# A change to a kernel

A Trainium2 kernel in raw Bass. Each change is traced through the code before it is run; then its result is given, and at the end why.

## The inputs

From the reference program:

~~~python
D_MODEL = 1024
BATCH = 1
SEQ = 512
DEPTH = 2
GRID_W = 64
CTX_LEN = 256
N_MIXERS = 4
F32 = jnp.float32
RMS_EPS = 1e-6
L2_EPS = 1e-6
ROPE_BASE = 10000.0
NA_HEADS = 16
NA_HEAD_DIM = D_MODEL // NA_HEADS
NA_WIN_ROWS = 8
NA_WIN_COLS = 16
GDN_HEADS = 8
GDN_HEAD_DIM = D_MODEL // GDN_HEADS
GDN_WIDTH = GDN_HEADS * GDN_HEAD_DIM
GDN_CONV = 3
GDN_CHUNK = 64
DIFF_HEADS = 8
DIFF_HEAD_DIM = D_MODEL // (2 * DIFF_HEADS)
DIFF_Q_BLOCK = 128
HY_ORDER = 2
HY_CONV = 3
HY_EMB_DIM = 33
HY_FILTER_WIDTH = 64
HY_MAX_DECAY = math.log(1e-2) / 0.3
HY_MIN_DECAY = math.log(1e-2) / 1.5
FFN_DIM = 2816
MOE_EXPERTS = 8
MOE_TOP_K = 2
MOE_FFN_DIM = 1408
kernel_name = 'hybrid_latent_diffusion_block'
~~~

The reference program's inputs, by name, type and shape:

~~~text
x: float32 [1, 512, 1024]
c: float32 [1, 1024]
ctx: float32 [1, 256, 1024]
c_ctx: float32 [1024]
ada_w: float32 [2, 1024, 6144]
ada_b: float32 [2, 6144]
norm_g: float32 [2, 2, 1024]
na_w_qkv: float32 [1024, 3072]
na_q_norm: float32 [64]
na_k_norm: float32 [64]
na_rpb: float32 [16, 15, 31]
na_w_o: float32 [1024, 1024]
gdn_w_qkv: float32 [1024, 3072]
gdn_conv: float32 [3, 3072]
gdn_w_gate: float32 [1024, 1024]
gdn_w_beta: float32 [2, 1024, 8]
gdn_w_decay: float32 [2, 1024, 8]
gdn_a_log: float32 [2, 8]
gdn_dt_bias: float32 [2, 8]
gdn_out_norm: float32 [128]
gdn_w_o: float32 [1024, 1024]
diff_w_qkv: float32 [1024, 3072]
diff_q_norm: float32 [64]
diff_k_norm: float32 [64]
diff_lambda: float32 [4, 64]
diff_out_norm: float32 [128]
diff_w_o: float32 [1024, 1024]
hy_w_in: float32 [1024, 3072]
hy_conv: float32 [3, 3072]
hy_filt_w1: float32 [33, 64]
hy_filt_b1: float32 [64]
hy_filt_freq: float32 [2, 64]
hy_filt_w2: float32 [64, 64]
hy_filt_b2: float32 [64]
hy_filt_w3: float32 [64, 4096]
hy_filt_b3: float32 [4096]
hy_skip: float32 [2, 1024]
hy_w_o: float32 [1024, 1024]
ffn_w_in: float32 [1, 1024, 5632]
ffn_w_out: float32 [1, 2816, 1024]
moe_router: float32 [1, 1024, 8]
moe_w_in: float32 [1, 8, 1024, 2816]
moe_w_out: float32 [1, 8, 1408, 1024]
~~~

## The kernel

This version passes the check below. Parts that the changes do not touch are left out, as marked.

~~~python
from contextlib import ExitStack
import numpy as np
import concourse.bass as bass
from concourse import mybir
F32 = mybir.dt.float32
U32 = mybir.dt.uint32
ALU = mybir.AluOpType
ACT = mybir.ActivationFunctionType
AX = mybir.AxisListType
P = 128
D = 1024
KD = D // P
CTX, LAT = 256, 512
TOK = CTX + LAT
GRID_R, GRID_C = 8, 64
BANK = 512
EPS = 1e-6
SLOT = 4096
SLOTS = 4
NA_HEADS, NA_HD = 16, 64
NA_PAIRS = NA_HEADS // 2
WIN_R, WIN_C = 8, 16
DR = 2 * WIN_R - 1
DC = 2 * WIN_C - 1
BIAS_DC = 2 * DC + 1
BIAS_RUN = 48 * DR
WIN = 256
# ... lines 28 to 30 left out
MASKED = -1e30
FFN = 2816
EXPERTS = 8
EFF = 1408
# ... lines 35 to 43 stand in the diff
C_BLK = C_CUMB + P
C_BEFORE = C_BLK + P
C_LEVF = C_BEFORE + P
C_LEVB = C_LEVF + 6 * CH
C_CUM64F = C_LEVB + 6 * CH
C_CUM64B = C_CUM64F + CH
C_STRICTF = C_CUM64B + CH
C_STRICTB = C_STRICTF + CH
# ... lines 52 to 69 stand in the diff
        c0 = np.clip(qcol - WIN_C // 2, 0, GRID_C - WIN_C)[:, None]
        kcol = start + np.arange(32)[None, :]
        c[:, C_WMASK + 32 * v:C_WMASK + 32 * v + 32] = np.where((kcol >= c0) & (kcol < c0 + WIN_C), 0.0, MASKED)
    c[:, C_CUMF:C_CUMF + P] = same & (row <= col)
    c[:, C_CUMB:C_CUMB + P] = same & (row >= col)
# ... lines 75 to 93 left out
S_C = 0
S_ADAB = S_C + 2 * KD
# ... lines 96 to 104 left out
def small_inputs(x):
    def groups(a):
# ... lines 107 to 112 left out
    parts = [
# ... lines 114 to 127 left out
    t[:, DC - 15:DC + 16, :] = rpb.transpose(0, 2, 1)[:, ::-1, ::-1]
    return np.concatenate([t.reshape(-1), np.zeros(BIAS_RUN, rpb.dtype)])
class Core:
    pass
# ... lines 132 to 140 stand in the diff
    m.ht = sb("hidden", KD * TOK)
    m.ring = sb("weight_ring", SLOTS * SLOT)
    m.work = sb("work", 19500)
    m.const = sb("constants", C_ALL)
    m.small = sb("small_inputs", S_ALL)
    m.mod = sb("modulation", 2 * 48 * 2)
    m.moda = sb("modulation_scale", 2 * 2 * KD * 2)
# ... lines 148 to 154 stand in the diff
    m.MOD = m.mod[:, :].rearrange("p (l c k v) -> p l c k v", l=2, c=6, k=KD)
    m.MODA = m.moda[:, :].rearrange("p (l n k v) -> p l n k v", l=2, n=2, k=KD)
    return m
def cut(m, at, cols):
    return m.work[:, at:at + cols]
def const(m, at, cols=P):
    return m.const[:, at:at + cols]
def semaphores(m, phase, names):
    return [m.ctx.enter_context(m.nc.semaphore(f"{phase}_{n}")) for n in names.split()]
def slot(m, n):
    return m.ring[:, n * SLOT:(n + 1) * SLOT]
ADA_EARLY = BANK // P
def modulation_scale(m, l, norm):
# ... lines 168 to 321 stand in the diff
        m.sq_base = [0, 0]
    sems = m.sq_sems + m.sq_base
    m.sq_base = [m.sq_base[0] + KD, m.sq_base[1] + KD - 2]
    return sems
def collect_squares(m, pool, sems, e, first=0):
    squared, collected, squared_0, collected_0 = sems
    pool.wait_ge(squared, squared_0 + e + 1)
    if e > 1:
        pool.wait_ge(collected, collected_0 + e - 1)
# ... lines 331 to 349 stand in the diff
            def _(sp):
                ahead(sp)
        @block.tensor
        def _(pe):
            for t in tiles:
                for src in (m.sq_sum, m.sq):
                    mm = nc.tensor.matmul(m.psum[0][:, t:t + 1], src[:, t * P:(t + 1) * P], const(m, C_MEAN, 1), start=(src is m.sq_sum),
                                          stop=(src is m.sq))
            mm.then_inc(summed, 1)
            pe.wait_ge(inverted, inverted_0 + 1)
            for b, (t0, t1, _) in enumerate(parts):
                for t in range(t0 // P, t1 // P):
                    mm = nc.tensor.matmul(m.psum[1 + b][:, t * P - t0:(t + 1) * P - t0], rs[:, t:t + 1].to_broadcast([P, P]), const(m, C_IDENT),
                                          start=True, stop=True)
                mm.then_inc(spread, 1)
        @block.scalar
        def _(act):
            nc.scalar.activation(warm, const(m, C_EPS, 1), ACT.Sqrt).then_inc(root, 1)
            act.wait_ge(summed, summed_0 + 1)
            nc.scalar.activation(rs[:, first // P:], m.psum[0][:, first // P:TOK // P], ACT.Sqrt, bias=const(m, C_EPS, 1)).then_inc(root, 1)
            for k in range(KD):
                for b, (t0, t1, v) in enumerate(parts):
                    act.wait_ge(scaled, scaled_0 + k * n + b + 1)
                    nc.scalar.activation(m.H[:, k, t0:t1], m.H[:, k, t0:t1], ACT.Identity, bias=m.MOD[:, layer, 3 * norm, k, v:v + 1],
                                         scale=m.MODA[:, layer, norm, k, v:v + 1]).then_inc(hidden, 1)
        @block.vector
        def _(dve):
            dve.wait_ge(root, root_0 + 2)
            nc.vector.reciprocal(rs[:, first // P:], rs[:, first // P:]).then_inc(inverted, 1)
            for k in range(KD):
                for b, (t0, t1, _) in enumerate(parts):
                    dve.wait_ge(spread, spread_0 + b + 1)
                    nc.vector.tensor_tensor(m.H[:, k, t0:t1], m.X[:, k, t0:t1], m.psum[1 + b][:, 0:t1 - t0], ALU.mult).then_inc(scaled, 1)
# ... lines 383 to 390 left out
def load_attention_bias(m, sp, pair):
    for h in range(2):
        src = bass.AP(tensor=m.dram["bias"].tensor, offset=(pair * 2 + h) * (BIAS_DC * DR), ap=[[DR, 16], [1, 8], [1, BIAS_RUN]])
        sp.dma_start(attention_bias(m)[:, h, :], src).then_inc(m.na_bias_in, 16)
def attention_ahead(m):
    m.na_w_in = semaphores(m, "na", "w_in0 w_in1")
    m.na_bias_in, = semaphores(m, "na", "bias_in")
    def ahead(sp):
        for u in range(2):
            load_attention_weights(m, sp, u, u)
        load_attention_bias(m, sp, 0)
    return ahead
# ... lines 403 to 413 stand in the diff
    def area(cols):
        at[0] += cols
        assert at[0] <= 19500 - 2 * BIAS_RUN
        return cut(m, at[0] - cols, cols)
# ... lines 418 to 422 left out
    sq = area(2 * P)
    ss, rstd = (area(6 * 4).rearrange("p (t g) -> p t g", t=6) for _ in range(2))
    table = attention_bias(m)
    bm = area(2 * 6 * WIN).rearrange("p (u h v n) -> p u h v n", u=2, h=2, v=3)
    S = area(4 * BANK).rearrange("p (s h n) -> p s h n", s=2, h=2)
# ... lines 428 to 430 left out
    ident = const(m, C_IDENT)
    adaw = dram["ada_w"].rearrange("l (k p) n -> l p k n", p=P)
    ORDER = (4, 5, 0, 1, 2, 3)
# ... lines 434 to 437 left out
    BATCHES = ((0, 4), (4, 6))
    NORM = {3: 0, 5: 1}
    ADA_SLABS = 2
    ADA_STEP, ADA_SUM_STEP = 1, 2
    ada_steps = ring_steps(2 * ADA_SLABS, 4)
    ada_rows = m.ring[:, SLOT + 3 * KD * P + 4 * P:2 * SLOT]
    def ada_slab(s):
        return m.ring[:, 2 * SLOT + s * KD * WIN:2 * SLOT + (s + 1) * KD * WIN].rearrange("p (k n) -> p k n", k=KD)
    def raw(t):
# ... lines 447 to 458 left out
    with nc.Block() as block:
        @block.sync
        def _(sp):
            def shift_v(u):
                sp.dma_start(vs[0:64, :, :], v[64:128, u, 2:5, :]).then_inc(shifted, 16)
                sp.dma_start(vs[64:128, :, :], v[0:64, u, 3:6, :]).then_inc(shifted, 16)
            sp.wait_ge(v_out, 6)
            shift_v(0)
            def body(i, u, pair, more):
                if more:
                    sp.wait_ge(bias_used, pair + 1)
                    load_attention_bias(m, sp, pair + 1)
                if not isinstance(i, int):
                    sp.wait_ge(projected, pair * 6 + 6)
                    load_attention_weights(m, sp, u, pair + 2)
                for j in range(ADA_SLABS):
                    s, _, _, before = ada_steps[u * ADA_SLABS + j]
                    sp.wait_ge(ada_used, i * (2 * ADA_SLABS) + before)
                    col = pair * (WIN * ADA_SLABS) + (2 * D + WIN * j)
                    sp.dma_start(ada_slab(s), adaw[0][:, :, bass.ds(col, WIN)]).then_inc(ada_in[s], 16)
                if not more:
                    sp.wait_ge(flipped, NA_PAIRS * 3)
                    sp.wait_ge(ada_summed, NA_PAIRS)
                    ahead(sp)
                if more:
                    sp.wait_ge(v_out, pair * 6 + 12)
                    sp.wait_ge(weighted, pair * N + 2 * N)
                    shift_v(1 - u)
            pairs(sp, body)
        @block.gpsimd
        def _(pool):
            def square(t, pair):
                pool.wait_ge(raw_out, pair * 6 + (t + 1))
                if t or not isinstance(pair, int) or pair:
                    pool.wait_ge(summed, pair * 6 + t)
                nc.gpsimd.tensor_tensor(sq, raw(t), raw(t), ALU.mult).then_inc(squared, 1)
            def bias(n, u):
                h, var = divmod(n, 3)
                src = table[:, h, :].rearrange("p (c r) -> p c r", r=DR)
                last = 47 - WIN_SHIFT[var]
                src = src[:, last - 31:last + 1, 0:WIN_R][:, ::-1, ::-1]
                mask = const(m, C_WMASK + 32 * var, 32).unsqueeze(2).broadcast_to([P, 32, WIN_R])
                nc.gpsimd.tensor_tensor(bm[:, u, h, var, :].rearrange("p (c r) -> p c r", r=WIN_R), src, mask,
                                        ALU.add).then_inc(bias_ready, 1)
            for t in range(6):
                square(t, 0)
            pool.wait_ge(bias_in, 32)
            for t in range(6):
# ... lines 507 to 515 stand in the diff
                for t in range(6):
                    square(t, pair + 1)
                    if t == 0:
                        pool.wait_ge(bias_in, pair * 32 + 64)
                    bias(t, 1 - u)
                pool.wait_ge(bias_ready, pair * 6 + 12)
                pool.sem_inc(bias_used, 1)
            pairs(pool, body)
        @block.tensor
        def _(pe):
            pe.sem_inc(ada_used, 2 * ADA_SLABS)
            pe.sem_inc(weighted, N)
# ... lines 528 to 536 left out
            def flip(g, pair):
                pe.wait_ge(scaled, pair * 2 + (g // 2 + 1))
# ... lines 539 to 580 left out
            def body(i, u, pair, more):
# ... lines 582 to 587 left out
                for n in range(N):
# ... lines 589 to 604 left out
                    for h in range(2):
                        pe.wait_ge(probs, (pair * N + n) * 2 + h + 1)
                        pe.wait_ge(turned_out, (pair * N + n) * 2 + h + 1)
                        for c in range(cols(n) // P):
                            mm = nc.tensor.transpose(m.psum[2 + h][:, c * P:(c + 1) * P], S[:, n % 2, h, c * P:(c + 1) * P], ident)
# ... lines 610 to 616 stand in the diff
                        pe.wait_ge(ada_out, pair + 1)
                        for g in range(2 * ADA_SLABS):
                            mm = nc.tensor.matmul(m.psum[5][:, CTX + 2 * g:CTX + 2 * g + 2], ada_rows[:, g * P:(g + 1) * P], const(m, C_FOUR, 2),
                                                  start=True, stop=True)
                        mm.then_inc(ada_summed, 1)
                    pe.wait_ge(turned_out, (pair * N + n) * 2 + 4)
                    if n == 0:
                        pe.wait_ge(out_copied, pair * 2 + 1)
                    if n == FIRST_LAT:
                        pe.wait_ge(out_copied, pair * 2 + 2)
# ... lines 627 to 637 left out
                    mm.then_inc(weighted, 1)
# ... lines 639 to 641 left out
        def _(act):
# ... lines 643 to 648 left out
            def take_root(batch, pair):
                t0, t1 = BATCHES[batch]
# ... lines 651 to 656 left out
            def exp(n, pair):
                for h in range(2):
                    b = 4 * (2 * (n % 2) + h)
                    act.wait_ge(maxed, (pair * N + n) * 2 + h + 1)
                    nc.scalar.activation(S[:, n % 2, h, 0:cols(n)], S[:, n % 2, h, 0:cols(n)], ACT.Exp,
                                         bias=stats[:, b:b + 1], accum_out=stats[:, b + 2:b + 3]).then_inc(exped, 1)
# ... lines 663 to 698 left out
        def _(dve):
# ... lines 700 to 703 left out
            def sums(t, pair):
                dve.wait_ge(squared, pair * 6 + (t + 1))
                nc.vector.tensor_reduce(ss[:, t], sq.rearrange("p (g n) -> p g n", g=4), AX.X, ALU.add).then_inc(summed, 1)
            def scale(batch, pair):
                t0, t1 = BATCHES[batch]
# ... lines 709 to 747 left out
            def body(i, u, pair, more):
                for n in range(N):
# ... lines 750 to 765 left out
                    if n == 3:
                        dve.wait_ge(weighted, pair * N + FIRST_LAT + N)
                        dve.wait_ge(ada_summed, pair + 1)
                        nc.vector.tensor_copy(m.O[:, bass.ds(pair, 1), 0:CTX], m.psum[5][:, 0:CTX].unsqueeze(1))
                        groups, first = 2 * ADA_SLABS, 2 * KD
                        b = m.small[:, bass.ds(pair * groups + (S_ADAB + first), groups)].unsqueeze(2).broadcast_to([P, groups, 2])
                        nc.vector.tensor_tensor(
                            m.mod[:, bass.ds(pair * (2 * groups) + 2 * first, 2 * groups)].rearrange("p (g v) -> p g v", v=2),
                            m.psum[5][:, CTX:CTX + 2 * groups].rearrange("p (g v) -> p g v", v=2), b, ALU.add).then_inc(mod_sum, 1)
                        dve.wait_ge(mod_sum, pair + 1)
                        dve.sem_inc(out_copied, 1)
                    if more and n == 5:
                        scale(1, pair + 1)
# ... lines 779 to 785 stand in the diff
        same = [x for x in range(n_slabs) if x % n_slots == j % n_slots]
        at = same.index(j)
        before = n_slabs + same[at - 1] + 1 if at else same[-1] + 1
# ... lines 789 to 843 stand in the diff
    wi = m.dram["ffn_w_in"][0].rearrange("(k p) (s n) -> p s k n", p=P, s=2)
    for ab in range(2):
        sp.dma_start(swiglu_chunk(m, c)[:, ab], wi[:, ab, :, column]).then_inc(m.ffn_w_in[c], 16)
def swiglu_ahead(m):
    m.ffn_w_in = semaphores(m, "ffn", "w_in0 w_in1")
    def ahead(sp):
        for c in range(2):
            load_swiglu_chunk(m, sp, c, slice(c * P, (c + 1) * P))
    return ahead
def swiglu(m):
    nc, dram = m.nc, m.dram
    FK = FFN // P
    CHUNKS = 2
    HT = TOK // 2
# ... lines 858 to 865 stand in the diff
    G = cut(m, 0, FK * TOK).rearrange("p (k t) -> p k t", k=FK)
    sa = cut(m, FK * TOK, TOK).rearrange("p (h t) -> p h t", h=2)
    p1, p5, u2 = (cut(m, (FK + 1) * TOK + n * HT, HT) for n in range(3))
    ada_rows = cut(m, (FK + 1) * TOK + 3 * HT, P)
    up = m.ring[:, 2 * SLOT:4 * SLOT]
    T1, T2, T4 = (up[:, n * HK * HT:(n + 1) * HK * HT].rearrange("p (k t) -> p k t", k=HK) for n in range(3))
    T3 = m.H[:, 0:HK, HT:TOK]
    ada_slab = up[:, 3 * HK * HT:3 * HK * HT + ADA * KD * P].rearrange("p (k n) -> p k n", k=KD)
    acc = up[:, 3 * HK * HT + ADA * KD * P:3 * HK * HT + 3 * ADA * KD * P // 2].rearrange("p (v n) -> p v n", v=2)[:, :, 0:ADA * P]
    adaw = dram["ada_w"][1].rearrange("(k p) n -> p k n", p=P)
    wo = dram["ffn_w_out"][0].rearrange("(k p) n -> p k n", p=P)
    B = m.psum
    UP = ("P1", "P5", "P6", "P2", "P7", "P3", "P4")
    CREDIT = 2 * len(UP)
    def raw(c, ab, half):
# ... lines 881 to 898 left out
    sums = square_sums(m)
    squared, collected, _, collected_0 = sums
# ... lines 901 to 904 left out
        before = sum(HELD[x][y] == n for x in range(r) for y in range(4))
        return buffer_in[n], (0 if n < 4 else 16 * FK) + 16 * (before + 1)
    with nc.Block() as block:
# ... lines 908 to 944 left out
        def _(pool):
# ... lines 946 to 963 left out
            for r in range(PAIRS):
                a, b, c, d, e = (buffers[n] for n in HELD[r])
                at = 4 * FK + 4 * r
# ... lines 967 to 1070 left out
        def _(act):
# ... lines 1072 to 1090 left out
            for e in range(KD):
                r, row = divmod(e, 2)
# ... lines 1093 to 1098 left out
                at = 4 * FK + 4 + 2 * e
# ... lines 1100 to 1108 left out
        def _(dve):
# ... lines 1110 to 1116 left out
            with dve.Fori(0, FK // CHUNKS) as i:
                for c in range(CHUNKS):
# ... lines 1119 to 1143 left out
                    at = i * CHUNKS + c
                    nc.vector.tensor_tensor(G[:, bass.ds(at, 1), lo], sa[:, 0:1], x[:, 0:HT].unsqueeze(1), ALU.mult).then_inc(gated, 1)
                    dve.wait_ge(ada_product, i * 4 + 2 * c + 4)
                    early = 48 + ADA_EARLY
                    bias = m.small[:, bass.ds(i * (CHUNKS * ADA) + (S_ADAB + early + c * ADA), ADA)].unsqueeze(2).broadcast_to([P, ADA, 2])
# ... lines 1149 to 1154 left out
            def add(r, name):
                n = OUT.index(name)
                x, y, z = (B[3 * (r % 2) + b] for b in range(3))
                bank = {"P1": x, "P2": z, "P5": y, "P6": x, "P3": y, "P7": x, "P4": z}[name]
                dve.wait_ge(product, out_done(r, name))
                if len(OUT) * r + n:
                    dve.wait_ge(added, len(OUT) * r + n)
# ... lines 1162 to 1167 left out
                op.then_inc(added, 1)
            dve.wait_ge(product, UP_DONE)
            dve.wait_ge(gated, 2 * FK + 4)
            nc.vector.tensor_tensor(OT1, G[:, 0:HF, hi], G[:, 0:HF, lo], ALU.subtract).then_inc(tokens_ok, 1)
            dve.wait_ge(tokens_ok, 4)
            nc.vector.tensor_tensor(OT2, G[:, HF:FK, hi], OT1, ALU.subtract).then_inc(tokens_ok, 1)
            add(0, "P1")
            add(0, "P2")
            dve.wait_ge(weights_ok, 4 * FK + 3)
            nc.vector.tensor_tensor(OT3, G[:, HF:FK, hi], OT3, ALU.subtract).then_inc(tokens_ok, 1)
            add(0, "P5")
            dve.wait_ge(tokens_ok, 5)
            nc.vector.tensor_tensor(OT4, G[:, HF:FK, lo], OT2, ALU.subtract).then_inc(tokens_ok, 1)
            for r in range(PAIRS):
                for name in OUT[3 if r == 0 else 0:]:
                    add(r, name)
# ... lines 1184 to 1190 stand in the diff
    SLABS = 6
    TURNS = 2 * EXPERTS
    HALF = 2 * P
    I32 = mybir.dt.int32
    w_in = semaphores(m, "moe", "w_in0 w_in1 w_in2 w_in3 w_in4 w_in5")
    out_in = semaphores(m, "moe", "out_in0 out_in1")
    gathered = semaphores(m, "moe", "gathered0 gathered1")
    scattered = semaphores(m, "moe", "scattered0 scattered1")
    (logits, logits_row, logits_turned, h_turned, h_even, h_odd, x_rows, rows_out, h_stored, rows_stored, gain_rows, gain_out, logits_ok, top,
     weights, route_exp, routed, ranked, rank_ok, table_ok, now_ok, built, picked, idx_ok, idx_kept, x_turned, x_out, product, silu_ok, gated,
     summed, sum_out, gate_ok, pool_go, ys_free) = semaphores(
# ... lines 1202 to 1204 left out
    at = [0]
# ... lines 1206 to 1211 left out
    HT = slab_4.rearrange("p (t d) -> p t d", t=4)
# ... lines 1213 to 1224 left out
    small = area(4 * 4).rearrange("p (w t) -> p w t", w=4)
# ... lines 1226 to 1236 left out
    hidden = dram["hidden_rows"]
    wi = dram["moe_w_in"].rearrange("l e (k p) (s n) -> (l e) p s k n", p=P, s=2)
    wo = dram["moe_w_out"].rearrange("l e (k p) n -> (l e) p k n", p=P)
    ident = const(m, C_IDENT)
    B = m.psum
# ... lines 1242 to 1418 left out
        def _(act):
            act.wait_ge(logits, 1)
            nc.scalar.copy(lrow[0:8, :], B[6][0:8, :]).then_inc(logits_row, 1)
            for n in range(1, 8, 2):
                act.wait_ge(h_turned, n + 1)
                nc.scalar.copy(HT[:, n // 2, BANK:D], B[n % 4][:, :]).then_inc(h_odd, 1)
            for t in range(4):
                act.wait_ge(h_even, t + 1)
                act.wait_ge(h_odd, t + 1)
                nc.scalar.dma_start(hidden[t * P:(t + 1) * P, :], HT[:, t, :]).then_inc(h_stored, 16)
            act.wait_ge(weights, 1)
            nc.scalar.activation(small[:, 1, :], small[:, 0, :], ACT.Exp).then_inc(route_exp, 1)
            for n in range(8):
                act.wait_ge(x_rows, n + 1)
                nc.scalar.copy(RT[:, n // 2, (n % 2) * BANK:(n % 2 + 1) * BANK], B[n % 4][:, :]).then_inc(rows_out, 1)
            for half in range(2):
                act.wait_ge(gain_rows, half + 1)
                if half == 0:
                    act.wait_ge(h_turned, 8)
                nc.scalar.copy(gain[half], B[4 + half][:, :]).then_inc(gain_out, 1)
            for t in range(4):
                act.wait_ge(rows_out, 2 * t + 2)
                nc.scalar.dma_start(m.out[0, t * P:(t + 1) * P, :], RT[:, t, :]).then_inc(rows_stored, 16)
            def turn(it, nb):
                N = nb * P
                for j in range(4):
                    act.wait_ge(x_turned, it * 4 + j + 1)
                    nc.scalar.copy(XG[:, 2 * j:2 * j + 2, 0:N], B[j][:, 0:2 * N].rearrange("p (k s) -> p k s", k=2)).then_inc(x_out, 1)
                for c in range(EK):
                    act.wait_ge(product, it * EK + EK + c + 1)
                    if c >= 2:
                        act.wait_ge(gated, it * EK + c - 1)
                    nc.scalar.activation(sa[:, c % 2, 0:N], B[c % 4][:, 0:N], ACT.Silu).then_inc(silu_ok, 1)
            rounds(act, turn)
# ... lines 1453 to 1578 left out
TILES = 6
# ... lines 1580 to 1594 left out
    nc, dram = m.nc, m.dram
    w_in = m.gdn_w_in
    gate_in, pre_pe, pre_act, pre_dve = semaphores(m, "gdn", "gate_in pre_pe pre_act pre_dve")
    at = [0, SLOT]
# ... lines 1599 to 1616 left out
    S, DM = tiles(PROBLEMS, CH), tiles(PROBLEMS, CH)
# ... lines 1618 to 1635 left out
    ident = const(m, C_IDENT)
    ident64 = const(m, C_ID64, CH)
    small = m.small
    B = m.psum
# ... lines 1640 to 1702 left out
        def _(sp):
            def body(h, prep, scan):
                if prep and scan:
                    sp.wait_ge(pe_step, TE.before(h, "v"))
                    load_head_weights(m, sp, h)
                if scan:
                    sp.wait_ge(pe_scan_step, TS.before(h - 1, "gate"))
                    sp.dma_start(W[:, 3], wg[:, :, bass.ds((h - 1) * P, P)]).then_inc(gate_in, 16)
            turns(sp, body)
# ... lines 1712 to 2321 left out
    for engine in (TE, SC, VE, GP, TS, SS, VS):
        assert engine.next == 0, engine.names[engine.next]
def build(nc, dram, out):
# ... lines 2325 to 2334 stand in the diff
        delta_net(m)
        project_to_residual(m, "go", 1, CTX, load=projection_ahead(m, "go", dram["gdn_w_o"]))
        norm_apply(m, 1, 1, first=CTX)
        experts(m)
_INS = ["x", "ctx", "ada_w", "na_w_qkv", "na_w_o", "gdn_w_qkv", "gdn_w_gate", "gdn_w_o", "ffn_w_in", "ffn_w_out",
        "moe_w_in", "moe_w_out"]
def kernel(**inputs):
# ... lines 2342 to 2348 left out
    dram = {n: nc.dram_tensor(f"in_{n}", a.shape, mybir.dt.from_np(a.dtype), kind="ExternalInput").ap()
            for n, a in arrays.items()}
    out = nc.dram_tensor("out", (1, LAT, D), F32, kind="ExternalOutput").ap()
    dram["hidden_rows"] = nc.dram_tensor("hidden_rows", (LAT, D), F32, kind="Internal").ap()
# ... lines 2353 to 2355 left out
~~~

## The check

Each version is built for the chip and then run in the instruction-level simulator with its race detector on. The run must end, and the outputs must be finite and agree with the reference within bounds. A version can fail by a data race, a semaphore race, a deadlock, NaN or inf, wrong values, a read of memory that it has not written, or a refusal by the build. The simulator fills memory that was never written with NaN and refuses most reads of bytes that still belong to an earlier tile.

## Change 1, to the kernel above

~~~diff
--- before.py
+++ after.py
@@ -35,9 +35,11 @@
 GH, GD = 8, 128
 CH = 64
 C_IDENT = 0
-C_MEAN = C_IDENT + P
-C_HALF = C_MEAN + P
-C_ONES = C_HALF + P
+C_EPS = C_IDENT + P
+C_FOUR = C_EPS + 4
+C_TOK = C_FOUR + 2
+C_MEAN = C_TOK + 4
+C_ONES = C_MEAN + 1
 C_WMASK = C_ONES + P
 C_CUMF = C_WMASK + 96
 C_CUMB = C_CUMF + P
@@ -52,18 +54,15 @@
 C_ID64 = C_STRICTB + CH
 C_IOTA = C_ID64 + CH
 C_SLOT = C_IOTA + EXPERTS
-C_EPS = C_SLOT + 2 * P
-C_FOUR = C_EPS + 4
-C_TOK = C_FOUR + 2
-C_ALL = C_TOK + 4
+C_ALL = C_SLOT + 2 * P
+C_EARLY = C_TOK + 4
 def constants():
     c = np.zeros((P, C_ALL), np.float32)
     i = np.arange(P)
     row, col = i[:, None], i[None, :]
     same = row // CH == col // CH
     c[:, C_IDENT:C_IDENT + P] = row == col
-    c[:, C_MEAN:C_MEAN + P] = 1.0 / D
-    c[:, C_HALF:C_HALF + P] = (row // NA_HD == col // NA_HD) / NA_HD
+    c[:, C_MEAN] = 1.0 / D
     c[:, C_ONES:C_ONES + P] = 1.0
     for v, (block, start) in enumerate(((0, 0), (1, 8), (3, 32))):
         qcol = 16 * block + i // 8
@@ -132,9 +131,8 @@
 def open_memory(nc, ctx, dram):
     m = Core()
     m.nc, m.ctx, m.dram = nc, ctx, dram
-    m.norm_sems = None
     m.sq_sems = None
-    m.spread_sem, m.spread_base = None, 0
+    m.proj_sems, m.proj_base = None, [0, 0, 0]
     def sb(name, cols):
         return ctx.enter_context(nc.sbuf_tensor(name, [P, cols], F32))
     m.xt = sb("residual", KD * TOK)
@@ -148,7 +146,7 @@
     m.sc = sb("silu_c", 2 * KD)[:, :]
     stat = sb("square_sums", 2 * TOK)
     m.sq_sum, m.sq = stat[:, 0:TOK], stat[:, TOK:2 * TOK]
-    m.sc32 = stat[:, 0:32 * KD].rearrange("p (k v) -> p k v", k=KD)
+    m.sc32 = sb("silu_c_wide", 32 * KD)[:, :].rearrange("p (k v) -> p k v", k=KD)
     m.psum = [ctx.enter_context(nc.psum_tensor(f"bank{i}", [P, BANK], F32)) for i in range(8)]
     m.X = m.xt[:, :].rearrange("p (k t) -> p k t", k=KD)
     m.H = m.ht[:, :].rearrange("p (k t) -> p k t", k=KD)
@@ -168,154 +166,127 @@
     g = m.small[:, S_NORM + (2 * l + norm) * KD:S_NORM + (2 * l + norm + 1) * KD]
     return m.nc.vector.scalar_tensor_tensor(out=m.MODA[:, l, norm], in0=m.MOD[:, l, 1 + 3 * norm], scalar=1.0,
                                             in1=g.unsqueeze(2).broadcast_to([P, KD, 2]), op0=ALU.add, op1=ALU.mult)
-def load_and_modulation(m):
+def load_and_norm(m, ahead):
     nc, dram = m.nc, m.dram
-    (small_in, turned, even_out, odd_out, silu_c, acc_ok, modulated, mod_sum, mod_scale) = semaphores(
-        m, "in", "small_in turned even_out odd_out silu_c acc_ok modulated mod_sum mod_scale")
+    (small_in, const_in, turned, even_out, odd_out, silu_c, sc_ok, squared, ada_product, ada_copied, ada_summed, mod_sum, mod_scale) = semaphores(
+        m, "in", "small_in const_in turned even_out odd_out silu_c sc_ok squared ada_product ada_copied ada_summed mod_sum mod_scale")
     tile_in = semaphores(m, "in", " ".join(f"tile_in{t}" for t in range(6)))
-    slab_in = semaphores(m, "in", " ".join(f"slab_in{n}" for n in range(SLOTS + 1)))
+    slab_in = semaphores(m, "in", " ".join(f"slab_in{n}" for n in range(4)))
+    m.norm_sems = semaphores(m, "norm", "summed root inverted spread scaled hidden")
+    _, root, inverted, spread, scaled, hidden = m.norm_sems
+    parts = [(CTX, TOK, 0), (0, CTX, 1)]
+    m.norm_base = [0, 1, 1, 2, 2 * KD, 2 * KD]
     raw = cut(m, 0, 6 * D).rearrange("p (t d) -> p t d", t=6)
-    sig = cut(m, 6 * D, 2 * KD)
-    VEC_SLABS = (0, 2, 4)
-    acc = cut(m, 6 * D + 2 * KD, len(VEC_SLABS) * 2 * BANK).rearrange("p (s v n) -> p s v n", s=len(VEC_SLABS), v=2)
+    slabs = [cut(m, 6 * D, SLOT), cut(m, 6 * D + SLOT, SLOT), slot(m, 2), slot(m, 3)]
+    slabs = [a.rearrange("p (k n) -> p k n", k=KD) for a in slabs]
+    at = 6 * D + 2 * SLOT
+    junk, ada_rows, sig, ss = cut(m, at, D), cut(m, at + D, BANK), cut(m, at + D + BANK, 2 * KD), cut(m, at + D + BANK + 2 * KD, 6)
+    SLABS = (2, 3, 0, 1)
     ident = const(m, C_IDENT)
+    B = m.psum
     lat = dram["x"][0].rearrange("(r c) d -> c r d", c=GRID_C)
-    adaw = dram["ada_w"].rearrange("l (k p) n -> l p k n", p=P)
-    def slab(s):
-        return (slot(m, s) if s < SLOTS else m.ht[:, 0:SLOT]).rearrange("p (k n) -> p k n", k=KD)
+    adaw = dram["ada_w"][0].rearrange("(k p) n -> p k n", p=P)
+    B_STAT, B_LAT, B_CTX = 4, 6, 7
     with nc.Block() as block:
         @block.sync
         def _(sp):
             sp.dma_start(m.small[:, :], dram["small"]).then_inc(small_in, 16)
-            sp.dma_start(m.const[:, :], dram["const"]).then_inc(small_in, 16)
+            sp.dma_start(m.const[:, 0:C_EARLY], dram["const"][:, 0:C_EARLY]).then_inc(small_in, 16)
             for t in range(6):
                 src = dram["ctx"][0, t * P:(t + 1) * P, :] if t < 2 else lat[16 * (t - 2):16 * (t - 1)]
                 sp.dma_start(raw[:, t, :], src).then_inc(tile_in[t], 16)
-            for s in range(SLOTS + 1):
-                src = adaw[0][:, :, s * BANK:(s + 1) * BANK] if s < SLOTS else adaw[1][:, :, 0:BANK]
-                sp.dma_start(slab(s), src).then_inc(slab_in[s], 16)
+            for j, s in enumerate(SLABS):
+                sp.dma_start(slabs[j], adaw[:, :, s * BANK:(s + 1) * BANK]).then_inc(slab_in[j], 16)
+            sp.dma_start(m.const[:, C_EARLY:C_ALL], dram["const"][:, C_EARLY:C_ALL]).then_inc(const_in, 16)
+            ahead(sp)
+            sp.wait_ge(const_in, 16)
+        @block.gpsimd
+        def _(pool):
+            nc.gpsimd.memset(m.sc32, 0.0).then_inc(sc_ok, 1)
+            pool.wait_ge(sc_ok, 1)
+            pool.wait_ge(silu_c, 2)
+            nc.gpsimd.tensor_copy(m.sc32[:, :, 0:2], m.sc.rearrange("p (k v) -> p k v", k=KD)).then_inc(sc_ok, 1)
         @block.tensor
         def _(pe):
             pe.wait_ge(small_in, 32)
             for n in range(12):
                 if n % 2 == 0:
                     pe.wait_ge(tile_in[n // 2], 16)
-                if n >= 6:
-                    pe.wait_ge((even_out, odd_out)[n % 2], (n - 6) // 2 + 1)
+                if n >= 4:
+                    pe.wait_ge((even_out, odd_out)[n % 2], (n - 4) // 2 + 1)
                 for k in range(4):
-                    mm = nc.tensor.transpose(m.psum[n % 6][:, k * P:(k + 1) * P],
+                    mm = nc.tensor.transpose(B[n % 4][:, k * P:(k + 1) * P],
                                              raw[:, n // 2, (4 * (n % 2) + k) * P:(4 * (n % 2) + k + 1) * P], ident)
                 mm.then_inc(turned, 1)
-            pe.wait_ge(silu_c, 2)
-            for s in range(SLOTS + 1):
-                if s in VEC_SLABS:
-                    continue
-                pe.wait_ge(slab_in[s], 16)
+            pe.wait_ge(inverted, 1)
+            for bank, (t0, t1, _) in zip((B_LAT, B_CTX), parts):
+                for t in range(t0 // P, t1 // P):
+                    mm = nc.tensor.matmul(B[bank][:, t * P - t0:(t + 1) * P - t0], ss[:, t:t + 1].to_broadcast([P, P]), ident, start=True, stop=True)
+                mm.then_inc(spread, 1)
+            pe.wait_ge(sc_ok, 2)
+            pe.wait_ge(even_out, 6)
+            pe.wait_ge(odd_out, 6)
+            for j, s in enumerate(SLABS):
+                pe.wait_ge(slab_in[j], 16)
+                for kk in range(2):
+                    for q in range(4):
+                        mm = nc.tensor.matmul(B[j][32 * q:32 * q + 32, :], m.sc32[:, 2 * q + kk, :], slabs[j][:, 2 * q + kk, :], start=(kk == 0),
+                                              stop=(kk == 1), skip_group_check=True)
+                mm.then_inc(ada_product, 1)
+                pe.wait_ge(ada_copied, j + 1)
                 for g in range(4):
-                    for k in range(KD):
-                        mm = nc.tensor.matmul(m.psum[6][:, 2 * (4 * s + g):2 * (4 * s + g) + 2], slab(s)[:, k, g * P:(g + 1) * P],
-                                              m.sc[:, 2 * k:2 * k + 2], start=(k == 0), stop=(k == KD - 1))
-            for j, s in enumerate(VEC_SLABS):
-                pe.wait_ge(acc_ok, (j + 1) * 2 * KD)
-                for g in range(4):
-                    for vec in range(2):
-                        c = 2 * (4 * s + g) + vec
-                        mm = nc.tensor.matmul(m.psum[6][:, c:c + 1], acc[:, j, vec, g * P:(g + 1) * P], const(m, C_ONES, 1), start=True, stop=True)
-            mm.then_inc(modulated, 1)
+                    at = 2 * (4 * s + g)
+                    mm = nc.tensor.matmul(B[B_STAT][:, at:at + 2], ada_rows[:, g * P:(g + 1) * P], const(m, C_FOUR, 2), start=True, stop=True)
+                mm.then_inc(ada_summed, 1)
         @block.scalar
         def _(act):
             act.wait_ge(small_in, 32)
             nc.scalar.activation(sig, m.small[:, S_C:S_C + 2 * KD], ACT.Sigmoid).then_inc(silu_c, 1)
-            for n in range(1, 12, 2):
-                act.wait_ge(turned, n + 1)
-                nc.scalar.copy(m.X[:, 4:8, (n // 2) * P:(n // 2 + 1) * P],
-                               m.psum[n % 6][:, :].rearrange("p (k t) -> p k t", k=4)).then_inc(odd_out, 1)
+            for t in range(6):
+                act.wait_ge(tile_in[t], 16)
+                nc.scalar.activation(junk, raw[:, t, :], ACT.Square, accum_out=ss[:, t:t + 1]).then_inc(squared, 1)
+                act.wait_ge(turned, 2 * t + 2)
+                nc.scalar.copy(m.X[:, 4:8, t * P:(t + 1) * P], B[(2 * t + 1) % 4][:, :].rearrange("p (k t) -> p k t", k=4)).then_inc(odd_out, 1)
+                act.wait_ge(squared, t + 1)
+            nc.scalar.activation(ss, ss, ACT.Sqrt, bias=const(m, C_EPS, 1), scale=1.0 / D).then_inc(root, 1)
+            for j in range(4):
+                act.wait_ge(ada_product, j + 1)
+                if j:
+                    act.wait_ge(ada_summed, j)
+                nc.scalar.copy(ada_rows, B[j][:, :]).then_inc(ada_copied, 1)
+            act.wait_ge(mod_scale, 1)
+            act.wait_ge(scaled, 2 * KD)
+            for t0, t1, v in reversed(parts):
+                for k in range(0, KD, 2):
+                    nc.scalar.activation(m.H[:, k, t0:t1], m.H[:, k, t0:t1], ACT.Identity, bias=m.MOD[:, 0, 0, k, v:v + 1],
+                                         scale=m.MODA[:, 0, 0, k, v:v + 1]).then_inc(hidden, 1)
         @block.vector
         def _(dve):
             dve.wait_ge(silu_c, 1)
             nc.vector.tensor_tensor(m.sc, sig, m.small[:, S_C:S_C + 2 * KD], ALU.mult).then_inc(silu_c, 1)
-            for n in range(0, 12, 2):
-                dve.wait_ge(turned, n + 1)
-                nc.vector.tensor_copy(m.X[:, 0:4, (n // 2) * P:(n // 2 + 1) * P],
-                                      m.psum[n % 6][:, :].rearrange("p (k t) -> p k t", k=4)).then_inc(even_out, 1)
-            dve.wait_ge(silu_c, 2)
-            for j, s in enumerate(VEC_SLABS):
-                dve.wait_ge(slab_in[s], 16)
-                for k in range(KD):
-                    if k:
-                        dve.wait_ge(acc_ok, (j * KD + k) * 2)
-                    for vec in range(2):
-                        out, x = acc[:, j, vec, :], m.sc[:, 2 * k + vec:2 * k + vec + 1]
-                        if k == 0:
-                            nc.vector.tensor_scalar(out, slab(s)[:, k, :], x, None, ALU.mult).then_inc(acc_ok, 1)
-                        else:
-                            nc.vector.scalar_tensor_tensor(out=out, in0=slab(s)[:, k, :], scalar=x, in1=out, op0=ALU.mult,
-                                                           op1=ALU.add).then_inc(acc_ok, 1)
-            dve.wait_ge(modulated, 1)
-            for g0, first, groups in ((0, 0, 2 * KD), (2 * KD, 48, ADA_EARLY)):
-                b = m.small[:, S_ADAB + first:S_ADAB + first + groups].unsqueeze(2).broadcast_to([P, groups, 2])
-                nc.vector.tensor_tensor(m.mod[:, 2 * first:2 * (first + groups)].rearrange("p (g v) -> p g v", v=2),
-                                        m.psum[6][:, 2 * g0:2 * (g0 + groups)].rearrange("p (g v) -> p g v", v=2), b, ALU.add).then_inc(mod_sum, 1)
-            dve.wait_ge(mod_sum, 2)
+            for t in range(6):
+                dve.wait_ge(turned, 2 * t + 1)
+                nc.vector.tensor_copy(m.X[:, 0:4, t * P:(t + 1) * P], B[(2 * t) % 4][:, :].rearrange("p (k t) -> p k t", k=4)).then_inc(even_out, 1)
+            dve.wait_ge(root, 1)
+            nc.vector.reciprocal(ss, ss).then_inc(inverted, 1)
+            dve.wait_ge(even_out, 6)
+            dve.wait_ge(odd_out, 6)
+            for k in range(KD):
+                for b, (t0, t1, _) in enumerate(parts):
+                    dve.wait_ge(spread, b + 1)
+                    nc.vector.tensor_tensor(m.H[:, k, t0:t1], m.X[:, k, t0:t1], B[(B_LAT, B_CTX)[b]][:, 0:t1 - t0], ALU.mult).then_inc(scaled, 1)
+            dve.wait_ge(ada_summed, 4)
+            b = m.small[:, S_ADAB:S_ADAB + 2 * KD].unsqueeze(2).broadcast_to([P, 2 * KD, 2])
+            nc.vector.tensor_tensor(m.mod[:, 0:4 * KD].rearrange("p (g v) -> p g v", v=2), B[B_STAT][:, 0:4 * KD].rearrange("p (g v) -> p g v", v=2), b,
+                                    ALU.add).then_inc(mod_sum, 1)
+            dve.wait_ge(mod_sum, 1)
             modulation_scale(m, 0, 0).then_inc(mod_scale, 1)
-def norm_modulate(m, name, layer, norm, first=0, ahead=None):
-    nc = m.nc
-    if m.norm_sems is None:
-        m.norm_sems = semaphores(m, "norm", "even_sq odd_sq summed root rstd_ok scaled hidden")
-        m.norm_base = [0] * 7
-    even_sq, odd_sq, summed, root, rstd_ok, scaled, hidden = m.norm_sems
-    even_0, odd_0, summed_0, root_0, rstd_0, scaled_0, hidden_0 = m.norm_base
-    n_tok = TOK - first
-    SQ = 4
-    sq = cut(m, 0, SQ * TOK).rearrange("p (s t) -> p s t", s=SQ)
-    rstd = cut(m, SQ * TOK, TOK)
-    norm_x = cut(m, (SQ + 1) * TOK, KD * TOK).rearrange("p (k t) -> p k t", k=KD)
-    parts = [(256, 768, 0)] + ([(0, 256, 1)] if first == 0 else [])
-    used = (KD // 2, KD // 2, KD, len(parts), 1, KD, KD * len(parts))
-    m.norm_base = [b + n for b, n in zip(m.norm_base, used)]
-    with nc.Block() as block:
-        if ahead:
-            @block.sync
-            def _(sp):
-                ahead(sp)
-        @block.gpsimd
-        def _(pool):
-            for k in range(0, KD, 2):
-                if k >= SQ:
-                    pool.wait_ge(summed, summed_0 + k - SQ + 1)
-                nc.gpsimd.tensor_tensor(sq[:, k % SQ, first:TOK], m.X[:, k, first:TOK], m.X[:, k, first:TOK],
-                                        ALU.mult).then_inc(even_sq, 1)
-        @block.tensor
-        def _(pe):
-            for k in range(KD):
-                pe.wait_ge((even_sq, odd_sq)[k % 2], (even_0, odd_0)[k % 2] + k // 2 + 1)
-                for b, (t0, t1, _) in enumerate(parts):
-                    mm = nc.tensor.matmul(m.psum[b][:, 0:t1 - t0], const(m, C_MEAN), sq[:, k % SQ, t0:t1],
-                                          start=(k == 0), stop=(k == KD - 1))
-                mm.then_inc(summed, 1)
-        @block.scalar
-        def _(act):
-            for k in range(1, KD, 2):
-                if k >= SQ:
-                    act.wait_ge(summed, summed_0 + k - SQ + 1)
-                nc.scalar.activation(sq[:, k % SQ, first:TOK], m.X[:, k, first:TOK], ACT.Square).then_inc(odd_sq, 1)
-            act.wait_ge(summed, summed_0 + KD)
-            for b, (t0, t1, _) in enumerate(parts):
-                nc.scalar.activation(rstd[:, t0:t1], m.psum[b][:, 0:t1 - t0], ACT.Sqrt,
-                                     bias=const(m, C_EPS, 1)).then_inc(root, 1)
-            for k in range(KD):
-                act.wait_ge(scaled, scaled_0 + k + 1)
-                for t0, t1, v in parts:
-                    nc.scalar.activation(m.H[:, k, t0:t1], norm_x[:, k, t0:t1], ACT.Identity, bias=m.MOD[:, layer, 3 * norm, k, v:v + 1],
-                                         scale=m.MODA[:, layer, norm, k, v:v + 1]).then_inc(hidden, 1)
-        @block.vector
-        def _(dve):
-            dve.wait_ge(root, root_0 + len(parts))
-            nc.vector.reciprocal(rstd[:, first:TOK], rstd[:, first:TOK]).then_inc(rstd_ok, 1)
-            dve.wait_ge(rstd_ok, rstd_0 + 1)
-            for k in range(KD):
-                nc.vector.tensor_tensor(norm_x[:, k, first:TOK], m.X[:, k, first:TOK], rstd[:, first:TOK],
-                                        ALU.mult).then_inc(scaled, 1)
+            dve.wait_ge(mod_scale, 1)
+            dve.wait_ge(scaled, 2 * KD)
+            for t0, t1, v in reversed(parts):
+                for k in range(1, KD, 2):
+                    nc.vector.tensor_scalar(m.H[:, k, t0:t1], m.H[:, k, t0:t1], m.MODA[:, 0, 0, k, v:v + 1], m.MOD[:, 0, 0, k, v:v + 1], ALU.mult,
+                                            ALU.add).then_inc(hidden, 1)
 def square_sums(m):
     if m.sq_sems is None:
         m.sq_sems = semaphores(m, "norm", "squared collected")
@@ -331,19 +302,14 @@
     m.nc.gpsimd.tensor_tensor(m.sq_sum[:, first:TOK], m.sq_sum[:, first:TOK], m.sq[:, first:TOK], ALU.add).then_inc(collected, 1)
 def norm_apply(m, layer, norm, first=0, ahead=None):
     nc = m.nc
-    if m.spread_sem is None:
-        m.spread_sem, = semaphores(m, "norm", "spread")
-    _, _, summed, root, inverted, scaled, hidden = m.norm_sems
-    _, _, summed_0, root_0, inverted_0, scaled_0, hidden_0 = m.norm_base
-    spread, spread_0 = m.spread_sem, m.spread_base
+    summed, root, inverted, spread, scaled, hidden = m.norm_sems
+    summed_0, root_0, inverted_0, spread_0, scaled_0, _ = m.norm_base
     tiles = range(first // P, TOK // P)
     rs = cut(m, 0, TOK // P)
     warm = cut(m, TOK // P, 1)
     parts = [(CTX, TOK, 0)] + ([(0, CTX, 1)] if first == 0 else [])
     n = len(parts)
-    used = (0, 0, 1, 2, 1, KD * n, KD * n)
-    m.norm_base = [b + u for b, u in zip(m.norm_base, used)]
-    m.spread_base += n
+    m.norm_base = [b + u for b, u in zip(m.norm_base, (1, 2, 1, n, KD * n, KD * n))]
     with nc.Block() as block:
         if ahead:
             @block.sync
@@ -403,11 +369,10 @@
 def neighbourhood_attention(m, ahead):
     nc, dram = m.nc, m.dram
     (projected, raw_out, v_out, squared, summed, root, inv, scaled, flipped, qk_ready, qk_gain, shifted, bias_ready, scored, biased, staged,
-     maxed, exped, inverted, probs, turned, turned_out, weighted, out_copied, bias_used, ada_used, ada_out, ada_summed, sc_ok, mod_sum,
-     mod_scale) = semaphores(
+     maxed, exped, inverted, probs, turned, turned_out, weighted, out_copied, bias_used, ada_used, ada_out, ada_summed, mod_sum,
+     ) = semaphores(
         m, "na", "projected raw_out v_out squared summed root inv scaled flipped qk_ready qk_gain shifted bias_ready scored biased staged "
-                 "maxed exped inverted probs turned turned_out weighted out_copied bias_used ada_used ada_out ada_summed sc_ok mod_sum "
-                 "mod_scale")
+                 "maxed exped inverted probs turned turned_out weighted out_copied bias_used ada_used ada_out ada_summed mod_sum")
     w_in, bias_in = m.na_w_in, m.na_bias_in
     ada_in = semaphores(m, "na", "ada_in0 ada_in1 ada_in2 ada_in3")
     at = [0]
@@ -507,9 +472,6 @@
                 bias(t, 0)
             pool.wait_ge(bias_ready, 6)
             pool.sem_inc(bias_used, 1)
-            nc.gpsimd.memset(m.sc32, 0.0).then_inc(sc_ok, 1)
-            pool.wait_ge(sc_ok, 1)
-            nc.gpsimd.tensor_copy(m.sc32[:, :, 0:2], m.sc.rearrange("p (k v) -> p k v", k=KD)).then_inc(sc_ok, 1)
             def body(i, u, pair, more):
                 if not more:
                     return
@@ -610,7 +572,6 @@
                         mm.then_inc(turned, 1)
                     halves(n, 1)
                     if n == ADA_STEP:
-                        pe.wait_ge(sc_ok, 2)
                         pe.wait_ge(qk_ready, pair * 3 + 3)
                         ada_products(i, u)
                     if n == ADA_SUM_STEP:
@@ -779,7 +740,7 @@
                 dve.wait_ge(weighted, pair * N + 2 * N)
                 nc.vector.tensor_copy(m.O[:, bass.ds(pair, 1), CTX:TOK], m.psum[4][:, :].unsqueeze(1)).then_inc(out_copied, 1)
             pairs(dve, body)
-            modulation_scale(m, 0, 1).then_inc(mod_scale, 1)
+            modulation_scale(m, 0, 1)
 def ring_steps(n_slabs, n_slots):
     steps = []
     for j in range(n_slabs):
@@ -789,55 +750,90 @@
         steps.append((j % n_slots, len(same), at + 1, before))
     return steps
 def projection_ahead(m, name, weight):
-    m.w_o_in = semaphores(m, name, "w_in0 w_in1")
+    if m.proj_sems is None:
+        m.proj_sems = semaphores(m, "proj", "w_in0 w_in1 product added")
     w = weight.rearrange("(k p) n -> p k n", p=P)
     def ahead(sp):
         for s in range(2):
-            sp.dma_start(slot(m, s).rearrange("p (k n) -> p k n", k=KD), w[:, :, s * BANK:(s + 1) * BANK]).then_inc(m.w_o_in[s], 16)
+            sp.dma_start(slot(m, s).rearrange("p (k n) -> p k n", k=KD), w[:, :, s * BANK:(s + 1) * BANK]).then_inc(m.proj_sems[s], 16)
     return ahead
-def project_to_residual(m, name, layer, first, load=None):
+def early_slab(m):
+    m.early_in, = semaphores(m, "no", "early_in")
+    adaw = m.dram["ada_w"][1].rearrange("(k p) n -> p k n", p=P)
+    return lambda sp: sp.dma_start(slot(m, 2).rearrange("p (k n) -> p k n", k=KD), adaw[:, :, 0:BANK]).then_inc(m.early_in, 16)
+def project_to_residual(m, name, layer, first, load=None, early=False):
     nc = m.nc
-    w_in = m.w_o_in
-    product, added = semaphores(m, name, "product added")
+    w_in, product, added = m.proj_sems[0:2], m.proj_sems[2], m.proj_sems[3]
+    w_in_0, product_0, added_0 = m.proj_base
+    ORDER = (0, 1, 2, 3, 5, 6, 7, 4) if early else range(KD)
+    m.proj_base = [w_in_0 + 16, product_0 + KD * (2 - first // CTX), added_0 + KD * (2 - first // CTX)]
+    if early:
+        ada_product, ada_copied, mod_sum = semaphores(m, name, "ada_product ada_copied mod_sum")
+        ada_slab = slot(m, 2).rearrange("p (k n) -> p k n", k=KD)
+        ada_rows = cut(m, KD * TOK, BANK)
     parts = [(CTX, TOK, 0)] + ([(0, CTX, 1)] if first == 0 else [])
     sums = square_sums(m)
     squared, collected, _, collected_0 = sums
     with nc.Block() as block:
         @block.scalar
         def _(act):
-            for g in range(KD):
-                act.wait_ge(added, (g + 1) * len(parts))
-                if g > 1:
-                    act.wait_ge(collected, collected_0 + g - 1)
-                nc.scalar.activation((m.sq if g else m.sq_sum)[:, first:TOK], m.X[:, g, first:TOK], ACT.Square).then_inc(squared, 1)
+            for e, g in enumerate(ORDER):
+                act.wait_ge(added, added_0 + (e + 1) * len(parts))
+                if e > 1:
+                    act.wait_ge(collected, collected_0 + e - 1)
+                nc.scalar.activation((m.sq if e else m.sq_sum)[:, first:TOK], m.X[:, g, first:TOK], ACT.Square).then_inc(squared, 1)
+                if early and e == 3:
+                    act.wait_ge(ada_product, 1)
+                    nc.scalar.copy(ada_rows, m.psum[0][:, :]).then_inc(ada_copied, 1)
         @block.gpsimd
         def _(pool):
-            for g in range(1, KD - 1):
-                collect_squares(m, pool, sums, g, first)
+            for e in range(1, KD - 1):
+                collect_squares(m, pool, sums, e, first)
         if load:
             @block.sync
             def _(sp):
                 load(sp)
         @block.tensor
         def _(pe):
-            for g in range(KD):
-                pe.wait_ge(w_in[g // 4], 16)
-                if g >= 4:
-                    pe.wait_ge(added, (g - 3) * len(parts))
+            for e, g in enumerate(ORDER):
+                pe.wait_ge(w_in[g // 4], w_in_0 + 16)
+                if e >= 4:
+                    pe.wait_ge(added, added_0 + (e - 3 if not early or e < 7 else 1) * len(parts))
+                if early and e == 7:
+                    pe.wait_ge(ada_copied, 1)
+                    pe.wait_ge(mod_sum, 1)
                 ws = slot(m, g // 4).rearrange("p (k n) -> p k n", k=KD)
                 for b, (t0, t1, _) in enumerate(parts):
                     for k in range(KD):
                         mm = nc.tensor.matmul(m.psum[2 * (g % 4) + b][:, 0:t1 - t0], ws[:, k, (g % 4) * P:(g % 4 + 1) * P],
                                               m.O[:, k, t0 - m.O_first:t1 - m.O_first], start=(k == 0), stop=(k == KD - 1))
                     mm.then_inc(product, 1)
+                if early and e == 3:
+                    pe.wait_ge(m.early_in, 16)
+                    pe.wait_ge(added, added_0 + len(parts))
+                    for kk in range(2):
+                        for q in range(4):
+                            mm = nc.tensor.matmul(m.psum[0][32 * q:32 * q + 32, :], m.sc32[:, 2 * q + kk, :], ada_slab[:, 2 * q + kk, :],
+                                                  start=(kk == 0), stop=(kk == 1), skip_group_check=True)
+                    mm.then_inc(ada_product, 1)
+                if early and e == 4:
+                    pe.wait_ge(ada_copied, 1)
+                    for n in range(4):
+                        mm = nc.tensor.matmul(m.psum[1][:, 2 * n:2 * n + 2], ada_rows[:, n * P:(n + 1) * P], const(m, C_FOUR, 2), start=True, stop=True)
+                    mm.then_inc(ada_product, 1)
         @block.vector
         def _(dve):
-            for g in range(KD):
+            for e, g in enumerate(ORDER):
                 for b, (t0, t1, v) in enumerate(parts):
-                    dve.wait_ge(product, g * len(parts) + b + 1)
+                    dve.wait_ge(product, product_0 + e * len(parts) + b + 1)
                     nc.vector.scalar_tensor_tensor(out=m.X[:, g, t0:t1], in0=m.psum[2 * (g % 4) + b][:, 0:t1 - t0],
                                                    scalar=m.MOD[:, layer, 2, g, v:v + 1], in1=m.X[:, g, t0:t1],
                                                    op0=ALU.mult, op1=ALU.add).then_inc(added, 1)
+                if early and e == 4:
+                    dve.wait_ge(ada_product, 2)
+                    b = m.small[:, S_ADAB + 48:S_ADAB + 52].unsqueeze(2).broadcast_to([P, ADA_EARLY, 2])
+                    nc.vector.tensor_tensor(m.mod[:, 96:96 + 2 * ADA_EARLY].rearrange("p (g v) -> p g v", v=2),
+                                            m.psum[1][:, 0:2 * ADA_EARLY].rearrange("p (g v) -> p g v", v=2), b, ALU.add).then_inc(mod_sum, 1)
 def swiglu_chunk(m, s):
     return slot(m, s)[:, 0:2 * KD * P].rearrange("p (s k n) -> p s k n", s=2, k=KD)
 def load_swiglu_chunk(m, sp, c, column):
@@ -858,8 +854,8 @@
     HK, HF = KD // 2, FK // 2
     w_in = m.ffn_w_in
     out_in = semaphores(m, "ffn", "out_in0 out_in1 out_in2 out_in3")
-    product, gated, silu_ok, added, acc_ok, mod_sum, mod_scale, copied, weights_ok, tokens_ok, late_ok, summed, ada_product = semaphores(
-        m, "ffn", "product gated silu_ok added acc_ok mod_sum mod_scale copied weights_ok tokens_ok late_ok summed ada_product")
+    product, gated, silu_ok, added, acc_ok, mod_sum, copied, weights_ok, tokens_ok, late_ok, summed, ada_product = semaphores(
+        m, "ffn", "product gated silu_ok added acc_ok mod_sum copied weights_ok tokens_ok late_ok summed ada_product")
     ada_in, = semaphores(m, "ffn", "ada_in")
     ADA = 2
     assert ADA_EARLY + ADA * FK == 48
@@ -1184,7 +1180,7 @@
                 if r == 0:
                     dve.wait_ge(mod_sum, FK + 1)
                     for norm in range(2):
-                        modulation_scale(m, 1, norm).then_inc(mod_scale, 1)
+                        modulation_scale(m, 1, norm)
 def experts(m):
     nc, dram = m.nc, m.dram
     EK = EFF // P
@@ -2325,10 +2321,9 @@
     with ExitStack() as ctx:
         m = open_memory(nc, ctx, dram)
         m.out = out
-        load_and_modulation(m)
-        norm_modulate(m, "n0", 0, 0, ahead=attention_ahead(m))
+        load_and_norm(m, ahead=attention_ahead(m))
         neighbourhood_attention(m, ahead=projection_ahead(m, "no", dram["na_w_o"]))
-        project_to_residual(m, "no", 0, 0)
+        project_to_residual(m, "no", 0, 0, load=early_slab(m), early=True)
         norm_apply(m, 0, 1, ahead=swiglu_ahead(m))
         swiglu(m)
         norm_apply(m, 1, 0, ahead=delta_net_ahead(m))
~~~

### Trace

1. The hunks, in order.
 - Constants: C_EPS, C_FOUR and C_TOK move next to C_IDENT. C_MEAN shrinks to one column, C_HALF goes, and C_EARLY is added.
 - `open_memory`: `proj_sems`/`proj_base` are added and `sc32` gets its own 256-column tensor.
 - `load_and_norm` replaces load_and_modulation and norm_modulate. It touches banks 0-3 (transposes, then ada products), 4 (sums), and 6 and 7 (spread rstd).
 - `norm_apply`: six shared semaphores and bases.
 - Attention: the `sc_ok` fill and its wait go, and so does a `mod_scale` increment.
 - `project_to_residual`: shared semaphores, a permuted ORDER, and an early ada slab through slot 2 and banks 0 and 1.
 - swiglu: `mod_scale` goes. `build`: new calls.

2. Constants. C_IDENT takes 0..127, C_EPS 128..131, C_FOUR 132..133, C_TOK 134..137 and C_MEAN 138. C_EARLY = C_TOK + 4 = 138, so the first DMA brings ident, eps and four. Does the new block read anything beyond that? It reads `ident`, `C_EPS` and `C_FOUR` only. The rest lands behind `sp.wait_ge(const_in, 16)` in the same block. C_MEAN is read as `const(m, C_MEAN, 1)`, one column, in norm_apply. Closed.

3. Space. Constants lose 255 columns and sc32 adds 256, which is a net of one column, 4 bytes per partition. In `work`, raw takes 6144, the two slabs 8192 and the rest 1024+512+16+6, ending at 15894. The bias prefetch lies at 19500 - 2*720 = 18060. No overlap.

4. Transposes in load_and_norm. Tile n goes to bank n%4. At n = 4, `wait_ge(even_out, 1)` covers the copy of n = 0. At n = 5 it is odd_out 1, covering n = 1. At n = 11, odd_out 4 means the copy of n = 7 is done, and bank 3 is the right one. The DVE copies bank (2t)%4 after turned 2t+1, and ACT copies (2t+1)%4 after 2t+2. That matches.

5. Statistics. ACT writes `ss[:, t]` by accumulator and waits `squared, t + 1` before junk is reused. Sqrt follows squared 6. The DVE takes the reciprocal after root 1, and PE spreads after inverted 1 into banks 6 (latent, 512 columns) and 7 (context, 256). The DVE multiplies after spread b+1 and increments scaled 16 times in all. Both users wait `scaled, 2 * KD` = 16. The new norm_base is [0,1,1,2,16,16], and summed is untouched here, so 0 is right; root 1, inverted 1, spread 2, and hidden 8+8 = 16. All agree.

6. Ada products in that block. PE waits even_out 6 and odd_out 6 before writing banks 0-3. For slab j it raises ada_product to j+1 and waits ada_copied j+1. ACT waits ada_summed j before it overwrites `ada_rows`. The four quadrants of one bank each begin with start, and the Trainium skill's PSUM page says a start clears bits per bank and quadrant, so they do not disturb each other. Each column pair of bank 4 is a single matmul, so later clears lose nothing. The DVE reads bank 4 after ada_summed 4. sc32 is zeroed (sc_ok 1), then filled after silu_c 2 (sc_ok 2), and PE waits 2. MOD and MODA are read by ACT and DVE after mod_scale 1. Closed.

7. Removed waits in attention. sc32 is now written two blocks' worth of code earlier, with PE having waited sc_ok 2 in that same earlier block, and no one writes it again in the printed lines. The dropped mod_scale increments have no printed wait on them.

8. Shared counters of the projection. `proj_base` after the early call is [16, 16, 16]: 8 groups times 2 parts for product and added. Each w_in gets 16 per projection. The second call uses first = CTX and waits w_in 32 and added 16 + (e-3). In the second call ORDER is 0..7 and group 4 reuses group 0's bank, waiting one add. Correct there.

9. Early ORDER is (0,1,2,3,5,6,7,4). Banks are `2 * (g % 4) + b`. Trips: e=0 uses banks 0,1; e=1 uses 2,3; e=2 uses 4,5; e=3 uses 6,7; e=4 (g=5) uses 2,3; e=5 (g=6) uses 4,5; e=6 (g=7) uses 6,7; e=7 (g=4) uses 0,1. Is each reuse behind the DVE's read of the earlier group? The DVE increments added after reading: banks 0,1 are free at added 2, 2,3 at 4, 4,5 at 6 and 6,7 at 8. The PE wait is `added_0 + (e - 3 if not early or e < 7 else 1) * len(parts)`: e=4 waits 2, e=5 waits 4, e=6 waits 6, e=7 waits 2.

10. So e=4 asks for 2 where 4 is needed. Do other waits of PE supply it? Before e=4, PE waits `m.early_in` 16, which comes from SP's DMA and says nothing of the DVE, and `added_0 + len(parts)`, again 2. The `ada_copied` wait stands after e=4's matmuls. w_in likewise comes from a DMA. Nothing orders the DVE's read of banks 2 and 3 for g=1 before the start=True matmuls of g=5 into them.

11. For e=5 and e=6 the short counts do close: PE waits ada_copied 1 after e=4, and ACT issues that copy only after its e=3 wait on added 8. Bank 0 for the ada product and bank 1 for the column sums wait added 2, enough for g=0. At e=7 ada_copied and mod_sum cover banks 0 and 1.

12. Can the block hang? PE at e=4 needs ada_copied. ACT needs added 8 and collected 2, both produced without PE's later work, and ada_product 1, raised already. The DVE at e=4 needs ada_product 2, which PE raises before e=5. No cycle.

13. Weighing. Timing would usually let the DVE finish g=1 while PE runs group 3 and the ada matmuls, so values may come out right. Still, no semaphore orders the access, and the PSUM page asks for a guard by bank and quadrant. The race detector should report the PE write of bank 2 or 3 at e=4 against the DVE read of g=1. No build refusal or certain earlier failure appeared. The forecast is a data race.

Verdict before the run: it fails with a data race (chance of passing: 8 in 100).

### Result

The version failed with a data race.

~~~text
PsumBankConflict: PSUM bank conflict (core 0): PE WRITE(bank2) and the earlier DVE READ(bank2) both use PSUM bank 2, partitions 0-31, and nothing orders them: the earlier instruction is DVE instruction #624 and engine PE is only synchronized with DVE instructions through #623.
Prior Instruction I-3443 : DVE TensorScalarPtr wait:S[proj_product]>=3 out=[dt.float32@residual_set+1024:[[6144, 128], [1, 512]]] in=[dt.float32@bank2_set:[[512, 128], [1, 512]], dt.float32@modulation_set+34:[[192, 128], [1, 1]], dt.float32@residual_set+1024:[[6144, 128], [1, 512]]] op0=AluOpType.mult reverse0=False op1=AluOpType.add reverse1=False apply_transpose=False is_tensor_scalar_addr=False is_scalar_tensor_tensor=True is_tensor_tensor_scan=False negate_second_output=False  update:S[proj_added]++1
Current Instruction I-3359 :  PE Matmult wait:S[proj_added]>=2 out=[dt.float32@bank2_set:[[512, 128], [1, 512]]] in=[dt.float32@work_set+256:[[19500, 128], [1, 512]], dt.float32@weight_ring_set+4224:[[16384, 128], [1, 128]]] start_tensor_calc=True stop_tensor_calc=False tile_size=(128, 128) tile_position=(0, 0) 
~~~

## Trying a fix

Step 10 found it. Current instruction I-3359 is PE's first matmul of g=5 at e=4, waiting `proj_added` >=2. Prior instruction I-3443, DVE #624, still reads bank 2 for g=1 after `proj_product` 3; PE is synchronized only through #623. The repair needs count 4.

~~~diff
--- before.py
+++ after.py
@@ -799,5 +799,5 @@
                 pe.wait_ge(w_in[g // 4], w_in_0 + 16)
                 if e >= 4:
-                    pe.wait_ge(added, added_0 + (e - 3 if not early or e < 7 else 1) * len(parts))
+                    pe.wait_ge(added, added_0 + (e - 3 if not early else e - 2 if e < 7 else 1) * len(parts))
                 if early and e == 7:
                     pe.wait_ge(ada_copied, 1)
~~~

Early trips 4, 5 and 6 now wait for 4, 6 and 8, the adds that free their own bank pairs. Trip 7 keeps 2 beside `ada_copied` and `mod_sum`, and the later projection keeps its counts. PE has already raised eight products and the ada product, so the DVE can reach 8 and no cycle forms. The remaining risk is a hidden fault in later blocks, which this stop left unrun; the printed counts there agree. Chance of passing: 88 in 100.

The patched version passed the check.

The passing run confirms that the counts 4, 6 and 8 remove the reported conflict and that no hidden fault follows in the simulator; the patched version was not run on a chip. The patch cures the fault. It gives up only the unsafe overlap at e=4: at e=5 and e=6 the wait on `ada_copied` already implied `added` 8, so the raised counts add no order there. The printed lines show no other place to mend.

## Why change 1 failed

The rule that decides the case is that two engines' accesses to one PSUM bank and quadrant must be ordered, which the Trainium skill's PSUM page states. That page says the chip does not arbitrate, so an overlap there gives an error and wrong reads. How often the two accesses would overlap on a chip was not measured.

Before the change the groups ran 0 to 7, so group g reused the banks of group g - 4, and `(g - 3) * len(parts)` counted the reads up to and including that group's.

The trace in hindsight. The forecast was right, and by the real cause, found in steps 9 and 10.

Step 7 is false in one place: "two blocks' worth of code earlier". `build` calls `load_and_norm` and then `neighbourhood_attention`, so `sc32` is filled in the block just before; its finding stands.

Step 13's remark that timing would usually let the DVE finish first is a guess, not run. The patched version's pass agrees with step 12 and with step 11 on banks 0 and 1: the simulator found no further race or hang there. It does not test step 11's claim that the short counts at e=5 and e=6 close, since the patch raises those waits too. Step 7 spoke only for printed lines on `mod_scale`.

To carry over. When a change permutes the order of groups over rotating PSUM banks, recompute for each trip which earlier trip last used the bank and check that the wait, or another wait that stands before the reuse, implies the count that trip's last read raises.
